# A change to a kernel

A Trainium2 kernel in raw Bass for eight cores. Each change is traced through the code before it is run; then its result is given, and at the end why.

## The inputs

From the reference program:

~~~python
D_MODEL = 1024
BATCH = 8
SEQ = 2048
DEPTH = 4
N_META = 16
EXPAND = 2
D_INNER = EXPAND * D_MODEL
POOL_WINDOWS = (2, 4, 8, 16)
N_POOL_GROUPS = len(POOL_WINDOWS)
POOL_GROUP = D_INNER // N_POOL_GROUPS
GLA_HEADS = 4
GLA_DK_TOTAL = D_INNER // 2
GLA_DK = GLA_DK_TOTAL // GLA_HEADS
GLA_DV = D_INNER // GLA_HEADS
GATE_RANK = 16
GATE_TAU = 16.0
CHUNK = 64
EPS = 1e-6
N_POOL_LAYERS = (DEPTH + 1) // 2
N_GLA_LAYERS = DEPTH // 2
GLA_IN = 2 * GLA_DK_TOTAL + 2 * D_INNER + GATE_RANK
kernel_name = "hybrid_pool_gla_meta_trunk"
def setup_inputs(seed: int = 0) -> dict:
    key = jax.random.key(seed)
    ks = jax.random.split(key, 16)
    f32 = jnp.float32
    nrm = lambda k, shape, s: jax.random.normal(k, shape, f32) * s
    return {
        "x": nrm(ks[0], (BATCH, SEQ, D_MODEL), 1.0),
        "meta": nrm(ks[1], (N_META, D_MODEL), 1.0),
        "final_norm": 1.0 + nrm(ks[2], (D_MODEL,), 0.02),
        "pool_norm": 1.0 + nrm(ks[3], (N_POOL_LAYERS, D_MODEL), 0.02),
        "pool_w_in": nrm(ks[4], (N_POOL_LAYERS, D_MODEL, 2 * D_INNER), D_MODEL ** -0.5),
        "pool_w_grp": nrm(ks[5], (N_POOL_LAYERS, N_POOL_GROUPS, POOL_GROUP, POOL_GROUP), POOL_GROUP ** -0.5),
        "pool_scale": 1.0 + nrm(ks[6], (N_POOL_LAYERS, D_INNER), 0.02),
        "pool_w_out": nrm(ks[7], (N_POOL_LAYERS, D_INNER, D_MODEL), D_INNER ** -0.5),
        "gla_norm": 1.0 + nrm(ks[8], (N_GLA_LAYERS, D_MODEL), 0.02),
        "gla_w_in": nrm(ks[9], (N_GLA_LAYERS, D_MODEL, GLA_IN), D_MODEL ** -0.5),
        "gla_w_gate2": nrm(ks[10], (N_GLA_LAYERS, GATE_RANK, GLA_DK_TOTAL), GATE_RANK ** -0.5),
        "gla_b_gate": nrm(ks[11], (N_GLA_LAYERS, GLA_DK_TOTAL), 0.1),
        "gla_head_norm": 1.0 + nrm(ks[12], (N_GLA_LAYERS, D_INNER), 0.02),
        "gla_w_out": nrm(ks[13], (N_GLA_LAYERS, D_INNER, D_MODEL), D_INNER ** -0.5),
    }
~~~

## The kernel

This version passes the check below. Parts that the changes do not touch are left out, as marked.

~~~python
from contextlib import ExitStack
import heapq
import numpy as np
import concourse.bass as bass
import concourse.mybir as mybir
from concourse.bass_utils import run_bass_kernel_spmd
F32 = mybir.dt.float32
BF16 = mybir.dt.bfloat16
AF = mybir.ActivationFunctionType
ALU = mybir.AluOpType
D = 1024
SEQ = 2048
NMETA = 16
L = SEQ + NMETA
NT = 17
DI = 2048
WINS = (2, 4, 8, 16)
GROUPS = (2, 3, 1, 0)
EPS = 1e-6
ENGS = ("pe", "act", "dve", "pool", "sp")
class Buf:
    __slots__ = ("name", "lw", "rd", "psum", "lo", "hi", "phase", "over")
    def __init__(self, name, psum=False, lo=None, hi=None, phase=None):
        self.name = name
        self.lw = None
        self.rd = []
        self.psum = psum
        self.lo, self.hi, self.phase = lo, hi, phase
        self.over = []
class Op:
    __slots__ = ("i", "eng", "fn", "deps", "dur", "tail", "sem", "bytes", "idx", "semval", "done", "prio", "users", "nd", "vc", "start", "tag", "chan")
class Prog:
    SEM = 120.0
    PE_SLACK = 400.0
    DMA_NS_PER_BYTE = 1.0 / 270.0
    DMA_FIX = 2200.0
    TR_FIX = 5000.0
    ROUNDS = 6
    def __init__(self):
        self.ops = []
        self.dsems = {}
        self.last_pe = None
    def _touch(self, op, reads, writes):
        deps = {}
        def need(o, raw):
            if o is None or o is op:
                return
            deps[o.i] = deps.get(o.i, False) or raw
        for b in reads:
            need(b.lw, True)
# ... lines 51 to 54 left out
            if b.psum:
                for r in b.rd:
                    if r.eng != op.eng:
                        need(r, False)
        for b in writes:
# ... lines 60 to 71 left out
        op.deps = deps
    def _new(self, eng, fn, reads, writes, dur, tail):
        op = Op()
        op.i = len(self.ops)
        op.eng, op.fn, op.dur, op.tail = eng, fn, dur, tail
        op.sem, op.bytes = None, 0
        op.prio = op.i
        self.ops.append(op)
        self._touch(op, reads, writes)
        if eng == "pe":
            self.last_pe = op
        return op
    def op(self, eng, fn, reads, writes, dur, tail=150.0):
        return self._new(eng, fn, reads, writes, dur, tail)
    def dma(self, queue, sem, fn, reads, writes, nbytes, chan="bulk", after=()):
        op = self._new(queue, fn, reads, writes, 1000.0 if queue == "pool" else 60.0, 0.0)
        op.sem, op.bytes, op.chan = sem, nbytes, chan
        for o in after:
            op.deps.setdefault(o.i, True)
        self.dsems.setdefault(sem, 0)
        return op
    def schedule(self):
        best = None
        for it in range(self.ROUNDS):
            self.list_schedule()
            if best is None or self.span < best[0]:
                best = (self.span, [o.prio for o in self.ops])
            self.deadlines()
        for o, p in zip(self.ops, best[1]):
            o.prio = p
        self.list_schedule()
    def deadlines(self):
        ops = self.ops
        late = [self.span] * len(ops)
        for o in reversed(ops):
            t = o.start if o.eng == "pe" else self.span
            for u in o.users if o.eng != "pe" else ():
                lat = 0.0 if o.eng == u.eng and o.sem is None else self.SEM
                fix = 0.0 if o.sem is None else (self.DMA_FIX if o.chan == "bulk" else self.TR_FIX) + o.bytes * self.DMA_NS_PER_BYTE
                t = min(t, late[u.i] - lat - o.tail - fix - (u.dur if u.eng != "pe" else 0.0))
            late[o.i] = t
        for o in ops:
            if o.eng in ("act", "dve", "pool"):
                o.prio = late[o.i] - o.dur
    def list_schedule(self):
        ops = self.ops
        for o in ops:
            o.users = []
            o.nd = len(o.deps)
            o.done = None
        for o in ops:
            for d in o.deps:
                ops[d].users.append(o)
        future = {e: [] for e in ENGS}
        ready = {e: [] for e in ENGS}
        free = {e: 0.0 for e in ENGS}
        order = {e: [] for e in ENGS}
        dma_free = {"bulk": 0.0, "tr": 0.0}
        def release(o):
            t = 0.0
            for d in o.deps:
                do = ops[d]
                lat = self.SEM + (self.PE_SLACK if o.eng == "pe" else 0.0)
                if do.eng == o.eng and do.sem is None:
                    lat = 0.0
                t = max(t, do.done + lat)
            heapq.heappush(future[o.eng], (t, o.prio, o.i))
        for o in ops:
            if o.nd == 0:
                release(o)
        left = len(ops)
        seq = []
        while left:
            best = None
            for e in ENGS:
                t = None
                if ready[e]:
                    t = free[e]
                elif future[e]:
                    t = max(free[e], future[e][0][0])
                if t is not None and (best is None or t < best[0]):
                    best = (t, e)
            t, e = best
            while future[e] and future[e][0][0] <= t:
                _, p, i = heapq.heappop(future[e])
                heapq.heappush(ready[e], (p, i))
            _, i = heapq.heappop(ready[e])
            o = ops[i]
            o.start = t
            free[e] = t + o.dur
            if o.sem is None:
                o.done = t + o.dur + o.tail
            else:
                s = max(t + o.dur, dma_free[o.chan])
                dma_free[o.chan] = s + o.bytes * self.DMA_NS_PER_BYTE
                o.done = dma_free[o.chan] + (self.DMA_FIX if o.chan == "bulk" else self.TR_FIX)
            order[e].append(o)
            seq.append(o)
            left -= 1
            for u in o.users:
                u.nd -= 1
                if u.nd == 0:
                    release(u)
        self.order = order
        self.seq = seq
        self.span = max(o.done for o in ops)
    def place(self):
        ops = self.ops
        cnt = {e: 0 for e in ENGS}
        dcount = {s: 0 for s in self.dsems}
        for e in ENGS:
            for o in self.order[e]:
                if o.sem is None:
                    cnt[e] += 1
# ... lines 186 to 193 left out
        for o in self.seq:
            k = known[o.eng]
            waits = {}
            for d, raw in sorted(o.deps.items(), reverse=True):
                do = ops[d]
                if do.sem is None:
                    if do.eng == o.eng == "pe":
                        continue
                    key, val = do.eng, do.idx
                else:
                    key, val = do.sem, do.semval
# ... lines 205 to 214 left out
            for key, val in waits.items():
                for d in o.deps:
                    do = ops[d]
                    dk = do.eng if do.sem is None else do.sem
                    if dk != key and dk in waits and do.vc.get(key, 0) >= val:
                        drop.append(key)
                        break
# ... lines 222 to 227 left out
            else:
                o.vc[o.sem] = o.semval
            self.q[o.eng].append((waits, o))
    def emit(self, nc, E):
        esem = {e: E(nc.semaphore("s_" + e)) for e in ENGS}
        dsem = {s: E(nc.semaphore("d_" + s)) for s in self.dsems}
        block = E(nc.Block())
        def replay(e, h):
            for waits, o in self.q[e]:
                for k, v in waits.items():
                    h.wait_ge(esem[k] if k in esem else dsem[k], v)
                ins = o.fn(h)
                if ins is None:
                    continue
                if o.sem is not None:
                    ins.then_inc(dsem[o.sem], 16)
                else:
                    ins.then_inc(esem[e], 1)
        @block.tensor
        def _(h):
            replay("pe", h)
        @block.scalar
        def _(h):
            replay("act", h)
        @block.vector
        def _(h):
            replay("dve", h)
        @block.gpsimd
        def _(h):
            replay("pool", h)
        @block.sync
        def _(h):
            replay("sp", h)
def host_consts():
# ... lines 262 to 271 left out
    c[:, 272:336] = inv.reshape(1, 64)
    return c
BLOCKS = [([0, 1], 0, 144)] + [([2 * k, 2 * k + 1], 144 + 256 * (k - 1), 256) for k in range(1, 8)] + [([16], 1936, 128)]
NB = len(BLOCKS)
def tile_col0(i):
    return 0 if i == 0 else NMETA + (i - 1) * 128
def free_n(ap):
    n = 1
    for s in ap.shape[1:]:
        n *= s
    return n
def build(n_layers=4):
    nc = bass.Bass("TRN2", target_bir_lowering=False)
    dt = lambda name, shape: nc.dram_tensor(name, shape, F32, kind="ExternalInput").ap()
# ... lines 286 to 295 left out
    out = nc.dram_tensor("out", [SEQ, D], F32, kind="ExternalOutput").ap()
    Yd = nc.dram_tensor("Yd", [16, 128, 2048], BF16, kind="Internal").ap()
    P = Prog()
    es = ExitStack()
    E = es.enter_context
    sb = lambda name, shape, dtype: E(nc.sbuf_tensor(name, shape, dtype))
# ... lines 302 to 314 left out
    half = sb("half", [128, 16], F32)
    ssb = sb("ssb", [128, NT], F32)
    rstd = sb("rstd", [128, NT], F32)
    rsm = sb("rsm", [128, 16], F32)
    msq = sb("msq", [128, 128], F32)
    msh = sb("msh", [128, 128], BF16)
    msl = sb("msl", [128, 128], BF16)
    psum = E(nc.psum_tensor("ps", [128, 8, 512], F32))
    PS = [psum[:, i, :] for i in range(8)]
    bank = [Buf("bank%d" % i, psum=True) for i in range(8)]
    hb = [[Buf("h0")]] + [[Buf("h%da" % i), Buf("h%db" % i)] for i in range(1, NT)]
    hnTb = [Buf("hnT%d" % i) for i in range(NT)]
    Wb = [Buf("W%d" % k) for k in range(8)]
    b_Ym = [Buf("Ym%d" % u) for u in range(4)]
    b_Yd = [[Buf("Yd%d_%d" % (i, u)) for u in range(4)] for i in range(16)]
    b_vec, b_gT = Buf("vec"), Buf("gT")
    b_stat = [Buf("stat%d" % i) for i in range(NT)]
    b_msq, b_mshl, b_rsm = Buf("msq"), Buf("mshl"), Buf("rsm")
    plan = [
        (0, [("Yra", 4096, BF16, [128, 16, 128])] + [("c%d" % k, 2048, BF16, [128, 8, 128]) for k in range(2)]),
        (8448, [("m0", 2048, F32, [128, 512]), ("m1", 2048, F32, [128, 512])]
         + [("c%d" % k, 2048, BF16, [128, 8, 128]) for k in range(2, 6)]),
        (23552, [("gbc", 4096, F32, [128, D]), ("hnb0", 2048, BF16, [128, D]), ("hnb1", 2048, BF16, [128, D])]),
        (32768, [("Yrc", 4096, BF16, [128, 16, 128])]),
        (40608, [("Yrb", 4096, BF16, [128, 16, 128])]),
        (0, [("SB", 4352, F32, [128, 4, 272]), ("Z0", 2048, BF16, [128, 4, 256]), ("Yt0", 2048, BF16, [128, 2, 4, 128]),
             ("SA", 4352, F32, [128, 4, 272]), ("Z1", 2048, BF16, [128, 4, 256]), ("Yt1", 2048, BF16, [128, 2, 4, 128]),
             ("U1", 4352, F32, [128, 4, 272]), ("ident", 256, BF16, [128, 128])]),
        (32768, [("U0", 4352, F32, [128, 4, 272])]),
        (40608, [("Wg", 4096, BF16, [128, 2048])]),
        (0, [("sz0", 2048, BF16, [128, 4, 256]), ("vb2", 1024, BF16, [128, 512]), ("kd1", 512, BF16, [128, 256]),
             ("kd2", 512, BF16, [128, 256]), ("am1", 256, BF16, [128, 128]), ("vb0", 1024, BF16, [128, 512]),
             ("y1", 1024, BF16, [128, 4, 128]), ("rb1", 512, F32, [128, 128]), ("kd0", 512, BF16, [128, 256]),
             ("gs0", 2048, F32, [128, 2, 256]), ("gs1", 2048, F32, [128, 2, 256]), ("S", 4096, F32, [128, 2, 512]),
             ("qe1", 1024, BF16, [128, 2, 256]), ("ke1", 1024, BF16, [128, 2, 2, 128]), ("Sb", 2048, BF16, [128, 2, 512]),
             ("vb1", 1024, BF16, [128, 512]), ("am0", 256, BF16, [128, 128]), ("y0", 1024, BF16, [128, 4, 128]),
             ("rb0", 512, F32, [128, 128]), ("sz1", 2048, BF16, [128, 4, 256]), ("tf", 2048, F32, [128, 4, 128]),
             ("o2", 1024, BF16, [128, 4, 128])]),
        (32768, [("glrT", 4128, BF16, [128, L]), ("Wglr", 512, BF16, [128, 8, 32]), ("wg2", 1024, BF16, [128, 512]),
                 ("el0", 32, F32, [128, 2, 2]), ("el1", 32, F32, [128, 2, 2]), ("el2", 32, F32, [128, 2, 2]), ("el3", 32, F32, [128, 2, 2]),
                 ("Eq", 2048, F32, [128, 2, 256]), ("Ek", 2048, F32, [128, 2, 256]),
                 ("qe0", 1024, BF16, [128, 2, 256]), ("ke0", 1024, BF16, [128, 2, 2, 128])]),
    ]
    A = {}
    tens = {}
    spots = []
    def spot(name, lo, hi):
        b = Buf(name, lo=lo, hi=hi)
        for c in spots:
            if b.lo < c.hi and c.lo < b.hi:
                b.over.append(c)
                c.over.append(b)
        return b
    top = 0
    for base, items in plan:
        fresh = []
        with ExitStack() as tmp:
            if base:
                tmp.enter_context(nc.sbuf_tensor("at%d" % len(spots), [128, base], mybir.dt.uint8))
            off = base
            for name, nbytes, dtype, shape in items:
                tens[name] = tmp.enter_context(nc.sbuf_tensor(name, shape, dtype))
# ... lines 377 to 392 left out
    T = tens
    def mm(reads, writes, lst, par=1.0):
        dur = 0.0
        for o_, l_, r_, st, sp_ in lst:
            dur += max(28.0, free_n(r_) / 2.4 + 2.5)
        def fn(e):
            ins = None
            for o_, l_, r_, st, sp_ in lst:
                ins = e.matmul(o_, lhsT=l_, rhs=r_, start=st, stop=sp_)
            return ins
        P.op("pe", fn, reads, writes, dur / par, 170.0)
    def tr(reads, writes, lst, idn):
        def fn(e):
            ins = None
            for o_, i_ in lst:
                ins = e.transpose(out=o_, in_=i_, identity=idn)
            return ins
        P.op("pe", fn, reads, writes, 57.0 * len(lst), 170.0)
    def xbar(sem, out_, in_, reads, writes, nbytes):
        P.dma("sp", sem, lambda q: q.dma_start_transpose(out=out_, in_=in_), reads, writes, nbytes, chan="tr")
    def act(reads, writes, out_, in_, func, scale=1.0, bias=0.0, accum=None, psum=False):
        n = free_n(in_)
        dur = n / 1.2 + (52.0 if psum else 94.0)
        for v in (scale, bias):
            if not isinstance(v, float):
                dur += 93.0
        if accum is not None:
            dur += 95.0
        kw = {}
        if accum is not None:
            kw["accum_out"] = accum
        if not (isinstance(bias, float) and bias == 0.0):
            kw["bias"] = bias
        P.op("act", lambda e: e.activation(out=out_, in_=in_, func=func, scale=scale, **kw), reads, writes, dur, 130.0)
    def dve_dur(n):
        return n / 0.96 + 120.0
    def stt(reads, writes, out_, a, s, b, op0, op1):
        P.op("dve", lambda e: e.scalar_tensor_tensor(out=out_, in0=a, scalar=s, in1=b, op0=op0, op1=op1),
             reads, writes, dve_dur(free_n(out_)) + (0.0 if isinstance(s, float) else 60.0), 100.0)
    def tt(eng, reads, writes, out_, a, b, op, fast=False):
        n = free_n(out_)
        P.op(eng, lambda e: e.tensor_tensor(out=out_, in0=a, in1=b, op=op), reads, writes,
             n / 1.92 + 120.0 if fast else dve_dur(n) if eng == "dve" else n * 1.75 + 150.0, 100.0)
    def copy(eng, reads, writes, out_, a):
        n = free_n(out_)
        P.op(eng, lambda e: e.tensor_copy(out=out_, in_=a), reads, writes,
             dve_dur(n) if eng == "dve" else n * 1.0 + 100.0, 100.0)
    def dma(queue, sem, out_, in_, reads, writes, nbytes, **kw):
        return P.dma(queue, sem, lambda q: q.dma_start(out=out_, in_=in_), reads, writes, nbytes, **kw)
    b_tri = Buf("tri")
    b_iw = b_m16 = Buf("iw")
    b_ones, b_eps, b_nb = Buf("ones"), Buf("eps"), Buf("nb")
    P.op("dve", lambda e: e.memset(ones[:], 1.0), [], [b_ones], 100.0)
    P.op("dve", lambda e: e.memset(epsc[:], EPS), [], [b_eps], 100.0)
# ... lines 447 to 450 left out
    free = list(range(8))
    wslot = {}
    wpend = []
    def take(key):
        wslot[key] = free.pop(0)
        return wslot[key]
    def give(*keys):
        for key in keys:
            free.append(wslot.pop(key))
    def wload(key, src, after=()):
        k = take(key)
        return dma("pool", "W%d" % k, Ws[k][:], src, [], [Wb[k]], 1 << 20, after=after)
    b_wuh = [Buf("wu0"), Buf("wu1")]
    def unit_pieces(ui):
        if units[ui][0] % 2 == 0:
            return [("wu", ui), ("wg", ui), ("z", ui)]
        return [("qk", ui), ("v", ui), ("z", ui)]
    def load_piece(key, after=()):
        what, ui = key
        if what == "wg":
            dma("pool", "Wg", tens["Wg"][:], wpack[ui][:, 0:2048], [], [A["Wg"]], 128 * 8192, after=after)
        elif what == "wo":
            li, blk = ui
            wload(("wo", blk), wo[li, blk], after)
        else:
            c0 = {"qk": 0, "v": 4096, "z": 8192 if units[ui][0] % 2 else 4096, "wu": 8192}[what]
            wload(key, wpack[ui][:, c0:c0 + 4096], after)
    def paced(n=1):
        for _ in range(n):
            if wpend and (free or wpend[0][0] == "wg"):
                load_piece(wpend.pop(0), [P.last_pe])
    rot = [0]
    pbanks = [(0, 1, 2, 3)]
    def proj_bank():
        rot[0] += 1
        return pbanks[0][rot[0] % len(pbanks[0])]
    def fold(ui):
        cs = wslot[("c", ui)] if ui == 0 else take(("c", ui))
        wk = wslot[("wu", ui)]
        WuT = Ws[wk][:, :].rearrange("p (fc n) -> p fc n", fc=4)
        wgv = tens["Wg"][:, :].rearrange("p (fc n) -> p fc n", fc=4)
        for mt in range(8):
            b = proj_bank()
            mm([Wb[wk], A["Wg"]] + ([b_wuh[mt // 4]] if ui == 0 else []), [bank[b]],
               [(PS[b][:, :], WuT[:, fc, mt * 128:(mt + 1) * 128], wgv[:, fc, :], fc == 0, fc == 3) for fc in range(4)])
            act([bank[b]], [Wb[cs]], Ws[cs][:, mt * 512:(mt + 1) * 512], PS[b][:, :], AF.Copy, psum=True)
        give(("wu", ui))
    def bc_tok(ap):
        return ap.unsqueeze(2).to_broadcast([128, 8, 16])
    def bc_kc(ap):
        return ap.unsqueeze(1).to_broadcast([128, 8, 16])
# ... lines 502 to 507 left out
        for t_, src in enumerate((msh, msl)):
# ... lines 509 to 513 left out
        m3 = msq[:, :].rearrange("p (k t) -> p k t", k=8)
# ... lines 515 to 517 left out
    def rsqrt(reads, writes, out_, in_):
        n = free_n(out_)
        P.op("dve", lambda e: e.tensor_scalar(out=out_, in0=in_, scalar1=EPS, scalar2=None, op0=ALU.add), reads, writes, 80.0, 100.0)
        P.op("pool", lambda e: e.tensor_tensor(out=out_, in0=out_, in1=half[:, 0:n], op=ALU.pow), writes + [b_eps], writes, 150.0, 100.0)
    def rms(i, k):
        act(hb[i], [b_hnb[k], b_stat[i]], hnb[k][:, :], h[:, i - 1, :], AF.Square, scale=D ** -0.5, accum=ssb[:, i:i + 1])
        rsqrt([b_stat[i]], [b_stat[i]], rstd[:, i:i + 1], ssb[:, i:i + 1])
    def norm_tile_pe(i, b):
        k = nrot[0] % 2
        nrot[0] += 1
        rms(i, k)
        stt(hb[i] + [b_stat[i], b_gbc], [b_hnb[k]], hnb[k][:, :], h[:, i - 1, :], rstd[:, i:i + 1], gbc[:, :], ALU.mult, ALU.mult)
        pT = PS[b][:, :].bitcast(BF16).rearrange("p (kc n) -> p kc n", kc=8)
        tr([b_hnb[k], A["ident"]], [bank[b]], [(pT[:, kc, :], hnb[k][:, kc * 128:(kc + 1) * 128]) for kc in range(8)], tens["ident"][:, :])
        c0 = tile_col0(i)
        act([bank[b]], [hnTb[i]], hnT[:, :, c0:c0 + 128], pT, AF.Copy, psum=True)
    def norm_tile(i):
        k = nrot[0] % 2
        nrot[0] += 1
        rms(i, k)
        stt(hb[i] + [b_stat[i], b_gbc], [b_hnb[k]], hnb[k][:, :], h[:, i - 1, :], rstd[:, i:i + 1], gbc[:, :], ALU.mult, ALU.mult)
        c0 = tile_col0(i)
        xbar("hnt%d" % k, hnT[:, :, c0:c0 + 128], hnb[k][:, :], [b_hnb[k]], [hnTb[i]], 262144)
    def load_gain(li):
        dma("sp", "gbc", gbc[:], gains[li:li + 1, :].partition_broadcast(128), [], [b_gbc], 524288)
    def norm_block(li, bi, b):
        for t_ in BLOCKS[bi][0]:
            if t_ == 0:
                norm_meta(li, b)
            else:
                norm_tile_pe(t_, 4)
    def glr_block(bi, b):
        tiles, c0, n = BLOCKS[bi]
        mm([hnTb[t_] for t_ in tiles] + [b_wglr], [bank[b]],
           [(PS[b][32 * (kc % 4):32 * (kc % 4) + 32, 0:n], Wglr[:, kc, :], hnT[:, kc, c0:c0 + n], kc < 4, kc >= 4) for kc in range(8)], 3.0)
        act([bank[b]], [b_glrT[bi]], glrT[:, c0:c0 + n], PS[b][:, 0:n], AF.Copy, psum=True)
    def final_tile(i):
        k = nrot[0] % 2
        nrot[0] += 1
        rms(i, k)
        stt(hb[i] + [b_stat[i], b_gbc], hb[i], h[:, i - 1, :], h[:, i - 1, :], rstd[:, i:i + 1], gbc[:, :], ALU.mult, ALU.mult)
        dma("sp", "out%d" % (i % 4), out[(i - 1) * 128:i * 128, :], h[:, i - 1, :], hb[i], [], 524288)
    def after_tile(li, t_):
        if li + 1 < n_layers:
            if t_ == 0:
                norm_meta(li + 1, 7)
            else:
                norm_tile(t_)
        elif t_ > 0:
            final_tile(t_)
    def offs_of(bi):
        tiles, c0, n = BLOCKS[bi]
        return [(t_, tile_col0(t_) - c0, NMETA if t_ == 0 else 128) for t_ in tiles]
    def y_store(t_, u, src, rd, sem):
        dma("sp", sem, Yd[t_ - 1][:, u * 512:(u + 1) * 512], src, rd, [b_Yd[t_ - 1][u]], 131072)
    def pool_layer(li, ui0):
        j = li // 2
        pbanks[0] = (0, 1, 2, 3, 5, 6, 7)
        for gi in range(4):
# ... lines 577 to 588 left out
            for bi in range(NB):
                if ui == 0 and bi == 3:
                    dma("pool", "cst2", tri[:], cst[:, 128:272], [], [b_tri], 65536, after=[xs[12]])
                if bi in ((3, 4, 5) if ui == 0 else (0, 1, 2, 3)):
# ... lines 593 to 602 left out
                def zpart():
                    for k in range(2):
                        b = proj_bank()
                        pz = PS[b][:, 0:2 * n].rearrange("p (f m) -> p f m", f=2)
                        mm(rd + [Wb[zs]], [bank[b]],
                           [(pz[:, f, :], Wz[:, kc, (2 * k + f) * 128:(2 * k + f + 1) * 128], hnT[:, kc, c0:c0 + n], kc == 0, kc == 7)
                            for f in range(2) for kc in range(8)])
                        act([bank[b]], [A[Zn]], Z[:, 2 * k:2 * k + 2, 0:n], pz, AF.Silu, psum=True)
# ... lines 611 to 625 left out
                def window():
                    e_ = 16 + n
                    steps = {2: [("SA", "U", 16, 1)], 4: [("SA", "U", 14, 1), ("SB", "SA", 16, 2)],
                             8: [("SA", "U", 10, 1), ("SB", "SA", 12, 2), ("SA", "SB", 16, 4)],
                             16: [("SA", "U", 2, 1), ("SB", "SA", 4, 2), ("SA", "SB", 8, 4), ("SB", "SA", 16, 8)]}[w]
                    fin = None
                    for dst, src, a, d in steps:
                        sn = Un if src == "U" else src
                        tt("dve" if d == 8 else "pool", [A[sn]], [A[dst]], T[dst][:, :, a:e_], T[sn][:, :, a:e_], T[sn][:, :, a - d:e_ - d], ALU.add)
                        fin = dst
                    F = T[fin]
                    if bi == 0:
                        iw = invw[:, u * 16:u * 16 + 16].unsqueeze(1).to_broadcast([128, 4, 16])
                        tt("dve", [A[fin], b_iw], [A[fin]], F[:, :, 16:32], F[:, :, 16:32], iw, ALU.mult)
                    stt([A[fin], A[Un]], [A[fin]], F[:, :, 16:e_], F[:, :, 16:e_], 1.0 / w, U[:, :, 16:e_], ALU.mult, ALU.subtract)
                    if n == 256:
                        tt("dve", [A[fin], A[Zn]], [A[Yn]], Yt[:, :, :, :].rearrange("p t f m -> p f t m"),
                           F[:, :, 16:e_].rearrange("p f (t m) -> p f t m", t=2), Z[:, :, 0:n].rearrange("p f (t m) -> p f t m", t=2), ALU.mult)
                    else:
                        for k, (t_, o, m) in enumerate(offs_of(bi)):
                            dst, db = (Ym[:, 4 * u:4 * u + 4, :], b_Ym[u]) if t_ == 0 else (Yt[:, k, :, :], A[Yn])
                            tt("dve", [A[fin], A[Zn]], [db], dst, F[:, :, 16 + o:16 + o + m], Z[:, :, o:o + m], ALU.mult)
                    for k, (t_, o, m) in enumerate(offs_of(bi)):
                        if t_ > 0:
# ... lines 650 to 657 left out
                else:
                    zpart()
                    upart()
                if gi == 3 and bi == NB - 1:
                    give(("c", ui), ("z", ui))
                if gi == 3 and bi == 8:
                    wo_sums((6, 2))
                window()
                if bi == 6 and gi < 3:
                    fold(ui + 1)
                if gi == 3 and bi == 4:
                    wo_sums((4, 5))
                if gi == 3 and bi == 5:
                    meta_out(li)
                    wo_sums((1,))
            if gi < 3:
                give(("c", ui), ("z", ui))
        for _ in out_phase(li):
            pass
    def meta_out(li):
        R = [wslot[("wo", k)] for k in range(4)]
        Bv = [Ws[k][:, :].rearrange("p (kc n) -> p kc n", kc=8) for k in R]
        if li + 1 < n_layers:
            pm = PS[7][:, 0:128].rearrange("p (k t) -> p k t", k=8)
            mm(b_Ym + [Wb[k] for k in R], [bank[7]],
               [(pm[:, dc, :], Bv[2 * (kc // 8) + dc // 4][:, kc % 8, (dc % 4) * 128:(dc % 4 + 1) * 128], Ym[:, kc, :], kc == 0, kc == 15)
                for dc in range(8) for kc in range(16)])
            tt("dve", [bank[7]] + hb[0], hb[0], hmf, hmf, PS[7][:, 0:128], ALU.add)
    def wo_sums(keys):
        for key, x, y, op in ((4, 0, 3, ALU.add), (5, 0, 1, ALU.add), (1, 1, 3, ALU.subtract), (6, 2, 3, ALU.add), (2, 2, 0, ALU.subtract)):
            if key in keys:
                k = take(("wo", key)) if key > 3 else wslot[("wo", key)]
                x, y = wslot[("wo", x)], wslot[("wo", y)]
                for c in range(0, 4096, 2048):
                    tt("dve", [Wb[x], Wb[y]], [Wb[k]], Ws[k][:, c:c + 2048], Ws[x][:, c:c + 2048], Ws[y][:, c:c + 2048], op, fast=True)
    def out_phase(li):
        last = li == n_layers - 1
        sl = {k: wslot[("wo", k)] for k in range(7)}
        Bv = {k: Ws[x][:, :].rearrange("p (kc n) -> p kc n", kc=8) for k, x in sl.items()}
        B11, B12m, B21m, B22, Bd, Bt, Bb = range(7)
        nb = "Yrb" if li % 2 == 0 else "Yrc"
        Ya, Yb = T["Yra"], T[nb]
        crot = [0]
        wpend.extend(unit_pieces(4 * li + 4) if not last else [])
        def pieces():
            while wpend and (free or wpend[0][0] == "wg"):
                load_piece(wpend.pop(0), [P.last_pe] if p == 1 else [])
        def comb(x, y, op):
            cn = "c%d" % (crot[0] % 6)
            crot[0] += 1
            rd = {id(b): b for b in (x[1], y[1])}
            tt("dve", list(rd.values()), [A[cn]], T[cn][:, :, :], x[0], y[0], op, fast=True)
            return T[cn], A[cn]
        for p in range(8):
            ta, tb = 2 * p + 1, 2 * p + 2
            for t_, yn in ((ta, "Yra"), (tb, nb)):
                dma("sp", yn, T[yn][:, :, :].rearrange("p k m -> p (k m)"), Yd[t_ - 1], b_Yd[t_ - 1], [A[yn]], 524288)
            A11, A12 = (Ya[:, 0:8, :], A["Yra"]), (Ya[:, 8:16, :], A["Yra"])
            A21, A22 = (Yb[:, 0:8, :], A[nb]), (Yb[:, 8:16, :], A[nb])
            hp = h[:, ta - 1:tb, :].rearrange("p t (c n) -> p (t c) n", c=2)
            hq = [hb[ta][0], hb[ta][1], hb[tb][0], hb[tb][1]]
            def prod(b, x, w):
                mm([x[1], Wb[sl[w]]], [bank[b]],
                   [(PS[b], x[0][:, kc, :], Bv[w][:, kc, :], kc == 0, kc == 7) for kc in range(8)])
            def pick(ap, i, j):
                return ap[:, i:j + 1:j - i, :]
            def addh(i, j, b, c=None):
                bufs = hq[i:j + 1]
                src = PS[b].unsqueeze(1).to_broadcast([128, 2, 512]) if c is None else psum[:, b:c + 1, :]
                tt("dve", [bank[b]] + ([] if c is None else [bank[c]]) + bufs, bufs, pick(hp, i, j), pick(hp, i, j), src, ALU.add)
            def side(b, k, plus, minus):
                mn = "m%d" % k
                act([bank[b]], [A[mn]], T[mn][:, :], PS[b], AF.Copy, psum=True)
                for q, op in ((plus, ALU.add), (minus, ALU.subtract)):
                    tt("pool", [A[mn], hq[q]], [hq[q]], hp[:, q, :], hp[:, q, :], T[mn][:, :], op)
            def m3():
                prod(2, A11, B12m)
                addh(1, 3, 2)
            def m4():
                prod(0, A22, B21m)
                addh(0, 2, 0)
            def m1(x):
                prod(1, x, Bd)
                addh(0, 3, 1)
            def m5(x):
                prod(5, x, B22)
                side(5, 0, 1, 0)
            def m2(x):
                prod(6, x, B11)
                side(6, 1, 2, 3)
            if p == 1:
                pieces()
            if p == 0:
                m5(comb(A11, A12, ALU.add))
                m2(comb(A21, A22, ALU.add))
                yield
                load_gain(min(li + 1, 4))
                if not last:
                    after_tile(li, 0)
                    if li % 2 == 0:
                        gla_consts((li + 1) // 2)
                m1(comb(A11, A22, ALU.add))
                m3()
                s6 = comb(A21, A11, ALU.subtract)
                s7 = comb(A12, A22, ALU.subtract)
                m4()
            else:
                s1 = comb(A11, A22, ALU.add)
                s5 = comb(A11, A12, ALU.add)
                m3()
                m4()
                s2 = comb(A21, A22, ALU.add)
                s6 = comb(A21, A11, ALU.subtract)
                s7 = comb(A12, A22, ALU.subtract)
                if p == 7:
                    give(("wo", B12m), ("wo", B21m))
                    pieces()
                m1(s1)
                m5(s5)
                m2(s2)
            prod(3, s7, Bb)
            prod(4, s6, Bt)
            addh(0, 3, 3, 4)
            if p == 7:
                give(*[("wo", k) for k in (Bd, B22, B11, Bt, Bb)])
            if li % 2 == 0 and p >= 2:
                glr_block(p - 2, 7)
            after_tile(li, ta)
            after_tile(li, tb)
        if last:
            return
        if li % 2 == 0:
            nxt = gla_layer(li + 1, 4 * li + 4)
            nxt.gates(0)
            nxt.start()
            nxt.run()
        else:
            fold(4 * li + 4)
    def gla_consts(j):
        dma("pool", "wglr", Wglr[:, :, :], wglrp[j].rearrange("p (kc n) -> p kc n", kc=8), [], [b_wglr], 128 * 8 * 32 * 4, after=[P.last_pe])
        for hd in range(2):
            load_wg2(j, hd)
    def load_wg2(j, hd):
        k = hd % 2
        dma("pool", "wg2%d" % k, wg2[:, k * 256:(k + 1) * 256], wg2p[j][:, hd * 256:(hd + 1) * 256], [], [b_wg2[k]], 128 * 1024, after=[P.last_pe])
    class GlaLayer:
        pass
    def gla_layer(li, ui0):
        j = li // 2
        last = li == n_layers - 1
        steps = [(hd, bi) for hd in range(4) for bi in range(NB)]
        S, Sb, o2 = T["S"], T["Sb"], T["o2"]
        Eq, Ek = T["Eq"], T["Ek"]
        prev_el = [None]
        def gates(k_):
            hd, bi = steps[k_]
            tiles, c0, n = BLOCKS[bi]
            el, b_el = T["el%d" % (k_ % 4)], A["el%d" % (k_ % 4)]
            offs = offs_of(bi)
            pg = PS[3][:, 0:2 * n].rearrange("p (f m) -> p f m", f=2)
            mm([b_glrT[bi], b_wg2[hd % 2]], [bank[3]],
               [(pg[:, dc, :], wg2[:, (hd % 2) * 256 + dc * 128:(hd % 2) * 256 + (dc + 1) * 128], glrT[:, c0:c0 + n], True, True)
                for dc in range(2)])
            for dc in range(2):
                act([bank[3], b_nb], [A["Eq"]], Eq[:, dc, 0:n], pg[:, dc, :], AF.Exp, scale=-1.0,
                    bias=nbias[:, j * 8 + hd * 2 + dc:j * 8 + hd * 2 + dc + 1], psum=True)
            act([A["Eq"]], [A["Eq"]], Eq[:, :, 0:n], Eq[:, :, 0:n], AF.Ln, bias=1.0)
            for dc in range(2):
                for t_, o, m in offs:
                    P.op("dve", lambda e, dc=dc, o=o, m=m: e.tensor_tensor_scan(
                        out=Eq[:, dc, o:o + m], data0=ones[:, 0:m], data1=Eq[:, dc, o:o + m], initial=0.0, op0=ALU.mult, op1=ALU.add),
                        [A["Eq"], b_ones], [A["Eq"]], m * 2 / 0.96 + 68.0, 100.0)
            act([A["Eq"]], [A["Ek"]], Ek[:, :, 0:n], Eq[:, :, 0:n], AF.Exp, scale=1.0 / 16)
            act([A["Eq"]], [A["Eq"]], Eq[:, :, 0:n], Eq[:, :, 0:n], AF.Exp, scale=-1.0 / 16)
            for k, (t_, o, m) in enumerate(offs):
                copy("pool", [A["Eq"]], [b_el], el[:, :, k:k + 1], Eq[:, :, o + m - 1:o + m])
        def proj_qk(k_):
            hd, bi = steps[k_]
            ws = wslot[("qk", ui0 + hd)]
            Wq = Ws[ws][:, 0:2048].rearrange("p (kc n) -> p kc n", kc=8)
            Wk = Ws[ws][:, 2048:4096].rearrange("p (kc n) -> p kc n", kc=8)
            tiles, c0, n = BLOCKS[bi]
            par = k_ % 2
            rd = [hnTb[t_] for t_ in tiles]
            qe, ke = T["qe%d" % par], T["ke%d" % par]
            b_qe, b_ke = A["qe%d" % par], A["ke%d" % par]
            for dst, bd, Wm in ((ke, b_ke, Wk), (qe, b_qe, Wq)):
# ... lines 845 to 851 left out
                else:
# ... lines 853 to 855 left out
                    else:
                        for k, (t_, o, m) in enumerate(offs_of(bi)):
# ... lines 858 to 861 left out
                            else:
                                tt("dve", [bank[b], A["Ek"]], [bd], ke[:, k, :, :], pq[:, :, o:o + 128], Ek[:, :, o:o + 128], ALU.mult)
        def turn_k(k_, k):
            offs = offs_of(steps[k_][1])
            if k < len(offs) and offs[k][0] < NT - 1:
                kn = "kd%d" % (offs[k][0] % 3)
                xbar(kn, T[kn][:, :].rearrange("p (f m) -> p f m", f=2), T["ke%d" % (k_ % 2)][:, k, :, :].rearrange("p f m -> p (f m)"),
                     [A["ke%d" % (k_ % 2)]], [A[kn]], 65536)
        def proj_vz(k_):
            hd, bi = steps[k_]
            vs, zs = wslot[("v", ui0 + hd)], wslot[("z", ui0 + hd)]
            Wv = Ws[vs][:, :].rearrange("p (kc n) -> p kc n", kc=8)
            Wz = Ws[zs][:, :].rearrange("p (kc n) -> p kc n", kc=8)
            tiles, c0, n = BLOCKS[bi]
            rd = [hnTb[t_] for t_ in tiles]
            sz, b_sz = T["sz%d" % (k_ % 2)], A["sz%d" % (k_ % 2)]
            for t_, o, m in offs_of(bi):
                b = proj_bank()
# ... lines 880 to 890 left out
            for k in range(2):
# ... lines 892 to 900 left out
                for f in range(2):
                    stt([bank[b], gsb, b_vec], [b_sz], sz[:, 2 * k + f, 0:n], pz[:, f, :], hnorm(j, hd * 4 + 2 * k + f), gs[:, f, 0:n],
                        ALU.mult, ALU.mult)
        def chunk(k_, k, t_, o, m):
            hd, bi = steps[k_]
            par = k_ % 2
            qe, ke, sz = T["qe%d" % par], T["ke%d" % par], T["sz%d" % par]
            b_qe, b_ke, b_sz = A["qe%d" % par], A["ke%d" % par], A["sz%d" % par]
            el, b_el = T["el%d" % (k_ % 4)], A["el%d" % (k_ % 4)]
            vn = "vb%d" % (t_ % 3)
            vb = T[vn]
            cp = t_ % 2
            kdn, amn, yn, rn = "kd%d" % (t_ % 3), "am%d" % cp, "y%d" % cp, "rb%d" % cp
            kd, am, y, rb, tf = T[kdn], T[amn], T[yn], T[rn], T["tf"]
            live = not (last and t_ == 0)
            if live:
                mm([b_ke, b_qe], [bank[4]],
                   [(PS[4][:, 0:m], ke[:, k, dc, :], qe[:, dc, o:o + m], dc == 0, dc == 1) for dc in range(2)])
                tt("dve", [bank[4], b_tri], [A[amn]], am[:, 0:m], PS[4][:, 0:m],
                   tri[:, 128:144] if t_ == 0 else tri[:, 0:128], ALU.mult)
                po = PS[5][:, 0:4 * m].rearrange("p (f m) -> p f m", f=4)
                lst = []
                for ec in range(4):
                    lst.append((po[:, ec, :], vb[:, ec * 128:(ec + 1) * 128], am[:, 0:m], True, t_ == 0))
                    if t_ > 0:
                        for dc in range(2):
                            lst.append((po[:, ec, :], Sb[:, dc, ec * 128:(ec + 1) * 128], qe[:, dc, o:o + m], False, dc == 1))
                mm([A[vn], A[amn], b_qe] + ([A["Sb"]] if t_ > 0 else []), [bank[5]], lst)
                act([bank[5]], [A["o2"]], o2[:, :, 0:m], po, AF.Square, psum=True)
                tt("pool", [A["o2"]], [A["o2"]], o2[:, 0:2, 0:m], o2[:, 0:2, 0:m], o2[:, 2:4, 0:m], ALU.add)
                tt("pool", [A["o2"]], [A["o2"]], o2[:, 0, 0:m], o2[:, 0, 0:m], o2[:, 1, 0:m], ALU.add)
                tt("dve", [bank[5], b_sz], [A["tf"]], tf[:, :, 0:m], po, sz[:, :, o:o + m], ALU.mult)
            if t_ < NT - 1:
                for dc in range(2):
                    b = 6 + dc
                    mm([A[kdn], A[vn]], [bank[b]], [(PS[b][:, :], kd[:, dc * 128:(dc + 1) * 128], vb[:, :], True, True)])
                    if t_ == 0:
                        copy("dve", [bank[b]], [A["S"]], S[:, dc, :], PS[b][:, :])
                    else:
                        pe_, pk_, pb_ = prev_el[0]
                        stt([bank[b], A["S"], pb_], [A["S"]], S[:, dc, :], S[:, dc, :], pe_[:, dc, pk_:pk_ + 1], PS[b][:, :],
                            ALU.mult, ALU.add)
                act([A["S"], b_el], [A["Sb"]], Sb[:, 0, :], S[:, 0, :], AF.Copy, scale=el[:, 0, k:k + 1])
                P.op("pool", lambda e: e.tensor_scalar(out=Sb[:, 1, :], in0=S[:, 1, :], scalar1=el[:, 1, k:k + 1], scalar2=None, op0=ALU.mult),
                     [A["S"], b_el], [A["Sb"]], 650.0, 100.0)
                prev_el[0] = (el, k, b_el)
            def finish():
                mm([A["o2"], b_ones], [bank[3]], [(PS[3][:, 0:m], ones[:], o2[:, 0, 0:m], True, True)])
                act([bank[3], b_eps], [A[rn]], rb[:, 0:m], PS[3][:, 0:m], AF.Ln, scale=1.0 / 512, bias=epsc[:, 0:1], psum=True)
                act([A[rn]], [A[rn]], rb[:, 0:m], rb[:, 0:m], AF.Exp, scale=-0.5)
                rbc = rb[:, 0:m].unsqueeze(1).to_broadcast([128, 4, m])
                if t_ == 0:
                    tt("dve", [A["tf"], A[rn]], [b_Ym[hd]], Ym[:, 4 * hd:4 * hd + 4, :], tf[:, :, 0:m], rbc, ALU.mult)
                else:
                    tt("pool", [A["tf"], A[rn]], [A[yn]], y[:, :, :], tf[:, :, :], rbc, ALU.mult)
                    y_store(t_, hd, y[:, :, :].rearrange("p f m -> p (f m)"), [A[yn]], "yw%d" % cp)
            if live:
                finish()
        def start():
            proj_qk(0)
            turn_k(0, 0)
            turn_k(0, 1)
            gates(1)
        def run():
            pbanks[0] = (0, 1, 2)
            for k_, (hd, bi) in enumerate(steps):
                ui = ui0 + hd
                if bi == 0:
                    if hd < 3:
                        wpend.extend(unit_pieces(ui + 1))
                    else:
                        wpend.extend([("wo", (li, k)) for k in range(4)])
                if bi < 4:
                    paced()
                proj_vz(k_)
                if k_ < 3:
                    glr_block(NB - 3 + k_, 4)
                if hd == 3 and bi == 5:
                    meta_out(li)
                    wo_sums((4,))
                if bi == NB - 1:
                    give(("v", ui), ("z", ui))
                    if hd == 3:
                        wo_sums((6, 2))
                        ph = out_phase(li)
                        next(ph)
                if k_ + 1 < len(steps):
                    proj_qk(k_ + 1)
                    turn_k(k_ + 1, 0)
                if bi == NB - 2:
                    give(("qk", ui))
                    if hd == 3:
                        wo_sums((5, 1))
                if k_ + 2 < len(steps):
                    gates(k_ + 2)
                for k, (t_, o, m) in enumerate(offs_of(bi)):
                    chunk(k_, k, t_, o, m)
                    if k == 0 and k_ + 1 < len(steps):
                        turn_k(k_ + 1, 1)
                if bi == NB - 1 and hd < 2:
                    load_wg2(j, hd + 2)
            for _ in ph:
                pass
        g = GlaLayer()
        g.gates, g.start, g.run = gates, start, run
        return g
    xv = x.rearrange("p (t d) -> p t d", t=16)
    def xload(i, after=()):
        return dma("sp", "x%d" % i, h[:, i - 1, :], xv[:, i - 1, :], [], hb[i], 524288, after=after)
    xs = [xload(1)]
    load_gain(0)
    dma("sp", "gT", gT[:], gainT[:, :], [], [b_gT], 20480)
    dma("sp", "meta", hmf, metaT[:, :], [], hb[0], 65536)
    dma("pool", "cst", tens["ident"][:], cst[:, 0:128], [], [A["ident"]], 65536)
    load_piece(("wg", 0))
    wuk = take(("wu", 0))
    src = wpack[0][:, 8192:12288].rearrange("p (fc n) -> p fc n", fc=4)
    dst = Ws[wuk][:, :].rearrange("p (fc n) -> p fc n", fc=4)
    wu = [dma("pool", "Wu%d" % k, dst[:, :, k * 512:(k + 1) * 512], src[:, :, k * 512:(k + 1) * 512], [], [b_wuh[k]], 1 << 20) for k in range(2)]
    dma("sp", "vec", vec[:], vecp[:, :], [], [b_vec], 40960, after=[xs[0]])
    dma("sp", "cst3", invw[:], cst[:, 272:344], [], [b_iw], 32768, after=[xs[0]])
    xs += [xload(i, [xs[0]]) for i in (2, 3)]
    load_piece(("z", 0), [wu[0]])
    xs += [xload(i, [wu[1]]) for i in (4, 5)]
    for i in range(6, NT):
        xs.append(xload(i, [xs[i - 3]]))
    P.op("dve", lambda e: e.tensor_scalar(out=nbias[:], in0=vec[:, 64:80], scalar1=-1.0, scalar2=None, op0=ALU.mult),
         [b_vec], [b_nb], 100.0)
    for li in range(0, n_layers, 2):
        pool_layer(li, 4 * li)
    P.schedule()
    P.place()
    fin = {}
    for o in P.ops:
        if o.sem is not None and o.sem.startswith("out"):
            fin[o.sem] = max(fin.get(o.sem, 0), o.semval)
    tail = Op()
    tail.sem, tail.fn = None, (lambda e: None)
    P.q["sp"].append((fin, tail))
    P.emit(nc, E)
    es.close()
    build.prog = P
    return nc
_NC_CACHE = {}
def prep_inputs(x, meta, final_norm, pool_norm, pool_w_in, pool_w_grp, pool_scale, pool_w_out,
# ... lines 1046 to 1052 left out
    for li in range(4):
# ... lines 1054 to 1058 left out
        for u in range(4):
            W = wp[4 * li + u]
# ... lines 1061 to 1089 left out
    xr = [np.ascontiguousarray(xs[b].reshape(16, 128, D).transpose(1, 0, 2).reshape(128, 16 * D)) for b in range(xs.shape[0])]
    return shared, xr
def kernel(x, meta, final_norm, pool_norm, pool_w_in, pool_w_grp, pool_scale, pool_w_out,
           gla_norm, gla_w_in, gla_w_gate2, gla_b_gate, gla_head_norm, gla_w_out, _n_layers=4, _cores=8):
    shared, xr = prep_inputs(x, meta, final_norm, pool_norm, pool_w_in, pool_w_grp, pool_scale, pool_w_out,
                             gla_norm, gla_w_in, gla_w_gate2, gla_b_gate, gla_head_norm, gla_w_out)
    if _n_layers not in _NC_CACHE:
        _NC_CACHE[_n_layers] = build(_n_layers)
    nc = _NC_CACHE[_n_layers]
    in_maps = [dict(shared, x=xr[b]) for b in range(_cores)]
    res = run_bass_kernel_spmd(nc, in_maps, core_ids=list(range(_cores)))
    return np.stack([res.results[b]["out"] for b in range(_cores)], axis=0)
~~~

## The check

Each version is built for the chip and then run in the instruction-level simulator with its race detector on. The run must end, and the outputs must be finite and agree with the reference within bounds. A version can fail by a data race, a semaphore race, a deadlock, NaN or inf, wrong values, a read of memory that it has not written, or a refusal by the build. The simulator fills memory that was never written with NaN and refuses most reads of bytes that still belong to an earlier tile.

## Change 1, to the kernel above

~~~diff
--- before.py
+++ after.py
@@ -96,15 +96,19 @@
             self.list_schedule()
             if best is None or self.span < best[0]:
                 best = (self.span, [o.prio for o in self.ops])
-            self.deadlines()
+            self.deadlines(it % 2 == 0)
         for o, p in zip(self.ops, best[1]):
             o.prio = p
         self.list_schedule()
-    def deadlines(self):
+    def deadlines(self, dense):
         ops = self.ops
+        due, t = {}, 0.0
+        for o in self.order["pe"]:
+            due[o.i] = t if dense else o.start
+            t += o.dur
         late = [self.span] * len(ops)
         for o in reversed(ops):
-            t = o.start if o.eng == "pe" else self.span
+            t = due[o.i] if o.eng == "pe" else self.span
             for u in o.users if o.eng != "pe" else ():
                 lat = 0.0 if o.eng == u.eng and o.sem is None else self.SEM
                 fix = 0.0 if o.sem is None else (self.DMA_FIX if o.chan == "bulk" else self.TR_FIX) + o.bytes * self.DMA_NS_PER_BYTE
@@ -336,6 +340,7 @@
          + [("c%d" % k, 2048, BF16, [128, 8, 128]) for k in range(2, 6)]),
         (23552, [("gbc", 4096, F32, [128, D]), ("hnb0", 2048, BF16, [128, D]), ("hnb1", 2048, BF16, [128, D])]),
         (32768, [("Yrc", 4096, BF16, [128, 16, 128])]),
+        (38560, [("Yrd", 4096, BF16, [128, 16, 128])]),
         (40608, [("Yrb", 4096, BF16, [128, 16, 128])]),
         (0, [("SB", 4352, F32, [128, 4, 272]), ("Z0", 2048, BF16, [128, 4, 256]), ("Yt0", 2048, BF16, [128, 2, 4, 128]),
              ("SA", 4352, F32, [128, 4, 272]), ("Z1", 2048, BF16, [128, 4, 256]), ("Yt1", 2048, BF16, [128, 2, 4, 128]),
@@ -695,8 +700,8 @@
         sl = {k: wslot[("wo", k)] for k in range(7)}
         Bv = {k: Ws[x][:, :].rearrange("p (kc n) -> p kc n", kc=8) for k, x in sl.items()}
         B11, B12m, B21m, B22, Bd, Bt, Bb = range(7)
-        nb = "Yrb" if li % 2 == 0 else "Yrc"
-        Ya, Yb = T["Yra"], T[nb]
+        na, nb = ("Yra", "Yrb") if li % 2 == 0 else ("Yrd", "Yrc")
+        Ya, Yb = T[na], T[nb]
         crot = [0]
         wpend.extend(unit_pieces(4 * li + 4) if not last else [])
         def pieces():
@@ -710,9 +715,9 @@
             return T[cn], A[cn]
         for p in range(8):
             ta, tb = 2 * p + 1, 2 * p + 2
-            for t_, yn in ((ta, "Yra"), (tb, nb)):
+            for t_, yn in ((ta, na), (tb, nb)):
                 dma("sp", yn, T[yn][:, :, :].rearrange("p k m -> p (k m)"), Yd[t_ - 1], b_Yd[t_ - 1], [A[yn]], 524288)
-            A11, A12 = (Ya[:, 0:8, :], A["Yra"]), (Ya[:, 8:16, :], A["Yra"])
+            A11, A12 = (Ya[:, 0:8, :], A[na]), (Ya[:, 8:16, :], A[na])
             A21, A22 = (Yb[:, 0:8, :], A[nb]), (Yb[:, 8:16, :], A[nb])
             hp = h[:, ta - 1:tb, :].rearrange("p t (c n) -> p (t c) n", c=2)
             hq = [hb[ta][0], hb[ta][1], hb[tb][0], hb[tb][1]]
@@ -759,8 +764,10 @@
                 m1(comb(A11, A22, ALU.add))
                 m3()
                 s6 = comb(A21, A11, ALU.subtract)
+                prod(4, s6, Bt)
                 s7 = comb(A12, A22, ALU.subtract)
                 m4()
+                prod(3, s7, Bb)
             else:
                 s1 = comb(A11, A22, ALU.add)
                 s5 = comb(A11, A12, ALU.add)
@@ -775,8 +782,8 @@
                 m1(s1)
                 m5(s5)
                 m2(s2)
-            prod(3, s7, Bb)
-            prod(4, s6, Bt)
+                prod(3, s7, Bb)
+                prod(4, s6, Bt)
             addh(0, 3, 3, 4)
             if p == 7:
                 give(*[("wo", k) for k in (Bd, B22, B11, Bt, Bb)])
~~~

### Trace

1. The hunks, in order.
 - `schedule`/`deadlines(dense)`: alters the due times given to PE ops, and through them the `prio` of act, dve and pool ops.
 - `plan`: adds `Yrd`, 4096 bytes at base 38560.
 - `out_phase` names: `na, nb` is (`Yra`,`Yrb`) for even `li` and (`Yrd`,`Yrc`) for odd `li`. The load loop and `A11`/`A12` follow `na`.
 - `p == 0`: `prod(4, s6, Bt)` moves up behind `s6`, and `prod(3, s7, Bb)` follows `m4()`. For `p > 0` both products enter the else branch in the old order. Banks 3 and 4 are touched.

2. Deadlines. `due` is filled from `self.order["pe"]`, which `list_schedule` sets just before the call, so every PE op has a key. With `dense`, the first three PE ops get 0, d0 and d0+d1. Round 0 is dense, round 1 is not, and round 5 is not. Does this alter any wait? `place` walks `o.deps`, and the printed code for `deps` never reads `prio`. `release` fires only when all dependencies have been issued, so any priorities give a legal topological order. PE ops keep `prio = i`. The dependencies stay as they are; issue order, wait values and timing move.

3. Products at p = 0. The emitted order after the yield is m1 (bank 1), m3 (bank 2), s6, bank 4, s7, m4 (bank 0), bank 3, then `addh(0, 3, 3, 4)`. Does anything use bank 3 or 4 between the products and `addh`? `m4` uses bank 0 only. The GLA chunk of step 35 uses banks 3 and 4, but `for _ in ph` resumes after the step loop, so its ops are emitted earlier and the `bank` buffers carry the dependence. `Bt` and `Bb` are wo keys 5 and 6. In the GLA layer key 5 is summed at bi 7 and key 6 before `next(ph)`; `sl` is formed with both present. For p = 1..7 the relative order is unchanged. No fault arises here.

4. The combination ring at p = 0 takes c0, c1 before the yield, then c2, c3, c4. Each is distinct, so the moved products read intact operands.

5. Bytes of the region at 32768:
 - glrT 32768..36896, Wglr ..37408, wg2 ..38432, four `el` tensors of 32 bytes ..38560.
 - Eq 38560..40608, Ek 40608..42656, qe0 ..43680, ke0 ..44704.
 - `Yrd` is 38560..42656, exactly Eq plus Ek. Yrc is 32768..36864, disjoint from it. U0 ends at 37120, below it.
 - Wg is 40608..44704, so it shares 40608..42656 with `Yrd`.
 The top of the region stays 44704, so there is no new space demand. 38560 is a multiple of 32.

6. Eq and Ek when `Yrd` is first loaded. `next(ph)` runs at k_ = 35. `gates(35)` was emitted at k_ = 33 and `proj_qk(35)` at k_ = 34, so the last readers of Eq and Ek precede the load. `chunk` at 35 takes qe1, ke1 and el3, which end at or below 38560. This overlap is sound as data use; `spot` records it in `over`.

7. Is Wg live while `Yrd` is in use? Take li = 1. `wpend.extend(unit_pieces(4 * li + 4))` adds the pieces of unit 8. Layer 2 is even, so they are `("wu", 8), ("wg", 8), ("z", 8)`. The slot count follows:
 - In head 3, qk, v, z and wo 0..3 hold seven slots, and `wo_sums((4,))` makes eight.
 - At bi 7 qk is given back and wo 5 taken: eight.
 - At bi 8 v and z are given back and wo 6 taken: seven. One slot is free.
 At p = 1, `pieces()` therefore loads wu 8 into that slot. The head is then `wg`, which needs no slot, so `load_piece` emits the DMA into `tens["Wg"]`. The z piece waits for p = 7.

8. Following those bytes through the trips:
 - p = 1: `Yrd` is loaded at the loop top, then `pieces()` writes Wg over 40608..42656, and afterwards s1, s5 and s7 are emitted, reading `Yrd`. The upper 2048 bytes of `Yrd` are kc 8..15, which is `A12`. s5 and s7 read them.
 - p = 2: the `Yrd` load rewrites 40608..42656, after the Wg load in program order. Those bytes are Wg columns 0..1023, the fc = 0 and fc = 1 quarters of `wgv`.
 - p = 7: the `Yrd` load rewrites them again with tile 15. `pieces()` at p = 7 reloads only z; wg has already left `wpend`.
 - After the loop, li = 1 reaches `fold(4 * li + 4)`, which multiplies `WuT[:, fc, ...]` by `wgv[:, fc, :]` for fc 0..3. Nothing reloads Wg first.
 So half of the contraction uses gated pool/GLA activations of tile 15 in place of weights. For unit 8, the first of layer 2, the folded matrix is wrong and finite.

9. Can dependencies rescue it? Waits only fix the order of accesses; the emitted program itself puts the `Yrd` loads between the Wg load and its reader. Under the old name, odd layers used `Yra` at 0..4096 and Yrc at 32768..36864, neither meeting 40608.

10. Is the p = 1 reader ordered against the Wg DMA? The printed read side is `need(b.lw, True)`, and the Wg buffer is another `Buf`. What `_touch` does with `over` on a read is left out (lines 51 to 54). If it adds the later overlapping writer, s5 and s7 read weights as `A12`, again finite and wrong. If it adds nothing, the Wg DMA on the pool queue and those DVE reads have no wait between them, which would be a race. The Trainium skill's DMA page says only the full completion count shows that data has landed. This branch cannot be settled from printed lines.

11. Other layers. Even `li` keeps `Yra`/`Yrb`. For li = 3 `last` is true, `unit_pieces` is not queued, and `Yrd` meets no live Wg. Layer 1 alone carries the fault.

12. Weighing. Whatever the schedule, Wg for unit 8 is half overwritten before `fold(8)`, and with weights of scale near 0.04 replaced by activations the error in one pool group far exceeds rounding. A race at p = 1 is possible but hangs on an unseen part of `_touch`, as would a build assertion on overlaps. The forecast is finite, wrong values.

Verdict before the run: it gives wrong values (chance of passing: 3 in 100).

### Result

The version read memory that it had not written, or went out of bounds.

~~~text
RuntimeError: Attempt to read data for sbuf tensor Yrd (id: 49) accessed memory that's potentially conflicting with
  - Wg (line 381, 
~~~

## Trying a fix

Steps 7, 8 and 10 found it: layer 1's `pieces()` at p = 1 loads `Wg` (40608..44704) over `Yrd` (38560..42656) before s5 and s7 read it. The message, cut after `line 381`, names that pair. A repair needs 4096 bytes clear of `Wg` and `Yrc`.

~~~diff
--- before.py
+++ after.py
@@ -340,6 +340,6 @@
          + [("c%d" % k, 2048, BF16, [128, 8, 128]) for k in range(2, 6)]),
         (23552, [("gbc", 4096, F32, [128, D]), ("hnb0", 2048, BF16, [128, D]), ("hnb1", 2048, BF16, [128, D])]),
-        (32768, [("Yrc", 4096, BF16, [128, 16, 128])]),
-        (38560, [("Yrd", 4096, BF16, [128, 16, 128])]),
+        (32416, [("Yrc", 4096, BF16, [128, 16, 128])]),
+        (36512, [("Yrd", 4096, BF16, [128, 16, 128])]),
         (40608, [("Yrb", 4096, BF16, [128, 16, 128])]),
         (0, [("SB", 4352, F32, [128, 4, 272]), ("Z0", 2048, BF16, [128, 4, 256]), ("Yt0", 2048, BF16, [128, 2, 4, 128]),
~~~

`Yrc` becomes 32416..36512 and `Yrd` 36512..40608: above `hnb1`'s end at 31744, below `Wg`, with the top unchanged. `Yrd` now covers `wg2` and the `el` tensors, but `chunk` at step 35 handles tile 16 and reads no `el`. If a left-out line tracks `wg2` without overlaps, the wait through `Eq` still puts its matmuls first. The main risk is a hidden user of 32416..32768, which the printed plan does not show. Chance of passing: 86 in 100.

The patched version passed the check.

The run confirms that `Yrd` at 36512 and `Yrc` at 32416 pass, with no second fault behind the refusal; the patched version was not run on a chip. The patch cures the fault and keeps both buffers and the load's place in the program. It gives up freedom from `el2`, which step 34's chunks still read, so the first `Yrd` load must now come after those reads. "A repair needs 4096 bytes" is too narrow: by the printed lines, loading `Wg` after the last `comb` would also do.

## Why change 1 failed

The deciding rule is the stated check's: it refuses most reads of bytes that still belong to another tile. That the latest writer owns them is inferred from the message and the order of the loads. Before the change odd layers used `Yra` and `Yrc`, which end at 4096 and 36864, clear of `Wg`. A chip would be harmed too, by the code's own order (not run).

The trace in hindsight. Step 12 ranked the faults wrongly. It chose `fold(8)`, although steps 8 and 10 had already met the earlier event at p = 1.

Step 10 allowed only two outcomes, "again finite and wrong" or a race, and said "This branch cannot be settled from printed lines". It never tested that read against the stated check. Under that rule, with the read ordered behind the `Wg` load, the outcome is a refusal, not wrong numbers. Whether the two are ordered rests on left-out lines, but neither branch lets the version run on to wrong values.

Step 8's overwrite before `fold` is real but later. Its "wrong and finite" fails by the same check, since `fold` would read bytes of `Wg` that `Yrd` had written. The patched version has neither fault. Recounted, the slots, byte ranges and tile 15 in steps 5 to 8 hold.

To carry over. When a buffer is moved onto bytes shared with a prefetched weight, list every load and read of both names trip by trip. Judge the first read after a foreign write by the checker's ownership rule before following values to the output.
